# A change to a kernel

A Trainium2 kernel in raw Bass. Each change is traced through the code before it is run; then its result is given, and at the end why.

## The inputs

From the reference program:

~~~python
D_MODEL = 1024
BATCH = 1
SEQ = 256
DEPTH = 2
N_A_LAYERS = DEPTH // 2
N_B_LAYERS = DEPTH - N_A_LAYERS
A_HEADS = 16
A_HEAD_DIM = D_MODEL // A_HEADS
MOBA_BLOCK = 256
MOBA_TOPK = 3
MOBA_QCHUNK = 64
B_HEADS = 8
B_HEAD_DIM = D_MODEL // (2 * B_HEADS)
B_QBLOCK = 128
D_FF = 128 * (-(-8 * D_MODEL // (3 * 128)))
CONV_WIDTH = 3
ROPE_THETA = 500000.0
ROPE_FRACTION = 4
LN_EPS = 1e-5
SUBLN_EPS = 1e-5
DEEPNORM_ALPHA = (2 * DEPTH) ** 0.25
DEEPNORM_BETA = (8 * DEPTH) ** -0.25
kernel_name = "yoco_moba_diffattn_convffn_deepnorm"
_drawn_inputs = setup_inputs
def setup_inputs(seed: int = 0) -> dict:
    key = jax.random.key(seed)
    ks = jax.random.split(key, 16)
    D = D_MODEL
    f32 = jnp.float32
    nrm = lambda k, shape, s: jax.random.normal(k, shape, f32) * s
    x = jax.random.normal(ks[0], (BATCH, SEQ, D), f32)
    offsets = jax.random.randint(ks[1], (BATCH, 1), 0, 1024, dtype=jnp.int32)
    positions = offsets + jnp.arange(SEQ, dtype=jnp.int32)[None, :]
    qkv_scale = jnp.concatenate([jnp.ones((2 * D,), f32), jnp.full((D,), DEEPNORM_BETA, f32)])
    a_w_qkv = nrm(ks[2], (N_A_LAYERS, D, 3 * D), D ** -0.5) * qkv_scale
    a_w_o = nrm(ks[3], (N_A_LAYERS, D, D), D ** -0.5 * DEEPNORM_BETA)
    kv_scale = jnp.concatenate([jnp.ones((D,), f32), jnp.full((D,), DEEPNORM_BETA, f32)])
    w_kv_shared = nrm(ks[4], (D, 2 * D), D ** -0.5) * kv_scale
    b_w_q = nrm(ks[5], (N_B_LAYERS, D, D), D ** -0.5)
    b_w_o = nrm(ks[6], (N_B_LAYERS, D, D), D ** -0.5 * DEEPNORM_BETA)
    b_lambda = nrm(ks[7], (N_B_LAYERS, 4, B_HEAD_DIM), 0.1)
    b_subln_g = 1.0 + nrm(ks[8], (N_B_LAYERS, 2 * B_HEAD_DIM), 0.02)
    ln_g = 1.0 + nrm(ks[9], (DEPTH, 2, D), 0.02)
    ln_b = nrm(ks[10], (DEPTH, 2, D), 0.02)
    ffn_w_in = nrm(ks[11], (DEPTH, D, 2 * D_FF), D ** -0.5)
    ffn_conv_w = nrm(ks[12], (DEPTH, CONV_WIDTH, D_FF), CONV_WIDTH ** -0.5)
    ffn_conv_b = nrm(ks[13], (DEPTH, D_FF), 0.01)
    ffn_w_out = nrm(ks[14], (DEPTH, D_FF, D), D_FF ** -0.5 * DEEPNORM_BETA)
    return {"x": x, "positions": positions, "a_w_qkv": a_w_qkv, "a_w_o": a_w_o,
            "w_kv_shared": w_kv_shared, "b_w_q": b_w_q, "b_w_o": b_w_o,
            "b_lambda": b_lambda, "b_subln_g": b_subln_g, "ln_g": ln_g, "ln_b": ln_b,
            "ffn_w_in": ffn_w_in, "ffn_conv_w": ffn_conv_w, "ffn_conv_b": ffn_conv_b,
            "ffn_w_out": ffn_w_out}
def setup_inputs(seed=0):
    import zlib
    import numpy as np
    out = dict(_drawn_inputs(seed))
    spreads = {}
    factors = {'b_subln_g': 23.923, 'ffn_conv_b': 8.0}
    for name, (base, spread) in spreads.items():
        noise = np.random.default_rng([zlib.crc32(name.encode()), seed]).standard_normal(out[name].shape)
        drawn = base * np.exp(spread * noise) if base else spread * noise
        out[name] = __import__('jax').numpy.asarray(drawn.astype(out[name].dtype))
    for name, factor in factors.items():
        out[name] = (out[name] * factor).astype(out[name].dtype)
    return out
~~~

## The kernel

This version passes the check below. Parts that the changes do not touch are left out, as marked.

~~~python
import math
from contextlib import ExitStack
import concourse.bass as bass
import numpy as np
from concourse import mybir
F32 = mybir.dt.float32
F32R = mybir.dt.float32r
I32 = mybir.dt.int32
ALU = mybir.AluOpType
ACT = mybir.ActivationFunctionType
AX = mybir.AxisListType
P = 128
RAW_RING = 3
RING = 4
CHUNK = 2048
FIRST = 3
PIECES = 4
WARM_UP = (6, 2, 2)
X_ORDER = (0, 2, 1, 3)
BATCH, MOVED = 4, 14
HIDDEN = 4
MOVE_AHEAD = 6
COLUMNS = ((0, 0), (1, 0), (0, 1), (1, 1), (2, 0), (2, 1))
MASKED = -1e30
SUM_EPS = 1e-5
ROPE_THETA = 500000.0
TWO_PI = 2.0 * math.pi
ROUND = 1.5 * 2.0 ** 23
def two_pi_pieces():
    rest, pieces = TWO_PI, []
    for _ in range(3):
        e = math.floor(math.log2(rest)) - 11
        piece = math.floor(rest / 2.0 ** e) * 2.0 ** e
        pieces.append(piece)
        rest -= piece
    return pieces
STEPS = {
# ... lines 38 to 63 left out
PV_GROUPS = ((0, 1, 2, 3), (4, 5, 6, 7), (8, 9, 10, 11), (12, 13), (14, 15))
PAIR_GROUP = [n for n, heads in enumerate(PV_GROUPS) for _ in heads[::2]]
LAG = {"move": 3.0, "prob_move": 3.0}
TURN_FILLS = ("probT", "outT")
LANDING, FIRST_LANDING = (6.2, 5.6), {3: 9.5, 4: 12.5, 5: 15.5}
HOP = (0.57, 0.11)
PATIENCE = (
# ... lines 71 to 75 left out
TAKES = (
# ... lines 77 to 82 left out
def column(mat, g):
    return COLUMNS.index((mat, g))
def rank(cg):
    return sum(mat < 2 for mat, _ in COLUMNS[:cg])
def mixer_schedule(layer, first_chunk):
    A = layer == 0
    after = {}
    def add(step, *needs):
        after[step] = [n for n in needs if n in after]
    chunk = lambda cg, kt: first_chunk + 2 * cg + kt // 4
    ahead = [] if A else [("proj", 1, kt, 0) for kt in range(4)]
    if A:
        products = [("proj", 0, kt, st) for kt in range(8) for st in range(2)]
    else:
        products = [("proj", 0, kt, 0) for kt in range(8)] + ahead + [("proj", 0, kt, 1) for kt in range(8)]
    products += [("proj", 1, kt, st) for kt in range(4) for st in range(2) if ("proj", 1, kt, st) not in ahead]
    products += [("proj", 1, kt, st) for kt in range(4, 8) for st in range(2)]
    products += [("proj", cg, 4 * h + k, st) for cg in range(2, 6) for h in range(2) for st in range(2) for k in range(4)]
    products += [("wo", kt, st, half) for st in range(2) for half in range(2) for kt in range(4)]
    products += [("wo", kt, 0, half) for two in ((4, 5), (6, 7)) for half in range(2) for kt in two]
    products += [("wo", kt, 1, half) for kt in range(4, 6) for half in range(2)]
    products += [("wo", kt, 1, half) for half in range(2) for kt in range(6, 8)]
# ... lines 105 to 125 left out
    for cg, (mat, g) in enumerate(COLUMNS):
        for st in range(2):
# ... lines 128 to 178 left out
    for kt in range(8):
        for st in range(2):
# ... lines 181 to 235 left out
        engine, takes = STEPS[step[0]]
# ... lines 237 to 250 left out
        elif step[0] in ("qkT_out", "probT_out") or not A and step[0] == "out_lo":
            turn_bank_free = end[step]
    return order
def yoco_trunk(nc, x, positions, a_w_qkv, a_w_o, w_kv_shared, b_w_q, b_w_o, b_lambda, b_subln_g,
               ln_g, ln_b, ffn_w_in, ffn_conv_w, ffn_conv_b, ffn_w_out, out):
    SEQ, D = x.shape[1], x.shape[2]
    LAYERS = ln_g.shape[0]
    DFF = ffn_w_out.shape[1]
    ST, KT = SEQ // P, D // P
    FT = DFF // P
    GROUPS = FT // 2
    HALF = D // 2
    ALPHA = (2 * LAYERS) ** 0.25
    SCALE = 64 ** -0.5
    LAMBDA_INIT = 0.8 - 0.6 * math.exp(-0.3 * (LAYERS // 2))
    ROT = 8
    assert (SEQ, D, LAYERS, FT % 2) == (256, 1024, 2, 0)
    QKV_CHUNKS, WO_CHUNKS = 12, 4
    LAYER_CHUNKS = QKV_CHUNKS + WO_CHUNKS + 3 * GROUPS
    CHUNKS = LAYERS * LAYER_CHUNKS
    MAPS = 16
    POOL_SPLITS = {}
    for layer in range(LAYERS):
# ... lines 274 to 278 left out
    POOL_PARTS = [part for n in range(2 * LAYERS) for st in range(ST) for parts in POOL_SPLITS.get((n, st), ([], [])) for part in parts]
    POOL_CHUNKS = sorted({c for c, _ in POOL_PARTS})
    SHARED = LAYER_CHUNKS + 1
    BY_HALVES = [QKV_CHUNKS + WO_CHUNKS + 1, LAYER_CHUNKS, SHARED, LAYER_CHUNKS + QKV_CHUNKS + WO_CHUNKS + 1]
    def pool_count(c, half):
        return POOL_PARTS.index((c, half)) + 1
    def by_vector(c):
        return (c, 1) not in POOL_PARTS
# ... lines 287 to 290 left out
    def second_behind(i):
        if i == GROUPS - 1:
            return [GROUPS - 4, GROUPS - 3]
        return [i - 3] if i >= 3 else []
# ... lines 295 to 298 left out
    def ffn_chunk(layer, i, which):
        return layer * LAYER_CHUNKS + QKV_CHUNKS + WO_CHUNKS + ffn_order.index((i, which))
    IN_CHUNKS = {ffn_chunk(layer, i, h) for layer in range(LAYERS) for i in range(GROUPS) for h in range(2)}
    def raw_count(c):
        return sum(32 if n in IN_CHUNKS else 16 for n in range(c % RAW_RING, c + 1, RAW_RING))
    ffn_moves_ahead = {}
    for layer in range(LAYERS):
# ... lines 306 to 308 left out
    for layer in range(LAYERS):
# ... lines 310 to 317 left out
    def turned_column(layer, n):
        return [c for c in COLUMNS if c[0] < 2][n % 4], layer + n // 4
    def x_position(n, f):
        return X_ORDER.index(f) if n == 0 else f
    def pairs_of(n):
        return slice(PV_GROUPS[n][0] // 2, PV_GROUPS[n][-1] // 2 + 1)
    def pair_cols(n):
        pairs = len(PV_GROUPS[n]) // 2
        return group_bank(n)[:, 0:pairs * SEQ].rearrange("p (k q) -> p k q", k=pairs)
    def group_bank(n):
        return turn_bank if n == len(PV_GROUPS) - 1 else out_bank
    def proj_bank(cg, st):
        return wide[2 + st] if cg == 1 else wide[st]
    with ExitStack() as ctx:
        def sb(name, shape, dt=F32):
            return ctx.enter_context(nc.sbuf_tensor(name, shape, dt))
        def sem(name):
            return ctx.enter_context(nc.semaphore(name))
        raw = [sb(f"raw{s}", [P, CHUNK]) for s in range(RAW_RING)]
# ... lines 337 to 345 left out
        v_rows = sb("v_rows", [P, ST, D])
        oT_hi = sb("oT_hi", [P, KT, SEQ], F32R)
        oT_lo = sb("oT_lo", [P, KT, SEQ], F32R)
        zeros = oT_hi[:, 0:2, :].rearrange('p a q -> p (a q)')
        hT_hi = [oT_hi[:, 2 * b:2 * b + 2, :] for b in range(HIDDEN)]
        hT_lo = [oT_lo[:, 2 * b:2 * b + 2, :] for b in range(HIDDEN)]
        masked = sb("masked", [P, 2, 3 * P])
        probs = sb("probs", [P, 4, 3 * P])
        probsT = sb("probsT", [P, 4, 3 * P])
        probsT_A = [probsT[:, :, :].rearrange("p s k -> p (s k)"), spare[:, :]]
        neg_max = sb("neg_max", [P, 4, ST])
        sums = sb("sums", [P, 4, ST])
        recips = sb("recips", [P, 4, ST])
        head_rows = spare[:, 0:2 * SEQ].rearrange("p (a q) -> p a q", a=2)
        head_out = spare[:, 2 * SEQ:3 * SEQ].rearrange("p (s d) -> p s d", s=ST)
        squares = spare[:, 3 * SEQ:4 * SEQ].rearrange("p (s d) -> p s d", s=ST)
        mean_sq = sb("mean_sq", [P, 2, ST])
        rms_inv = sb("rms_inv", [P, 2, ST])
        conv = headT[0][:, 0:2, :]
# ... lines 365 to 406 left out
        def bank(name):
            return ctx.enter_context(nc.psum_tensor(name, [P, 512], F32))
# ... lines 409 to 412 left out
        side = [score_bank[0], score_bank[1], turn_bank, out_bank]
# ... lines 414 to 416 left out
        hi_done, lo_done, chunk_used = sem("hi_done"), sem("lo_done"), sem("chunk_used")
        x_in = [sem(f"x_in{f}") for f in range(2 * ST)]
        pos_in, small_in, norm_in, out_stored = sem("pos_in"), sem("small_in"), sem("norm_in"), sem("out_stored")
        consts_done = sem("consts_done")
        angle_done, sines_done, lam_dot_done, lam_exp_done = (
            sem("angle_done"), sem("sines_done"), sem("lam_dot_done"), sem("lam_exp_done"))
        pool_step, dve_step = sem("pool_step"), sem("dve_step")
        xT_filled, xhi_done, xlo_done = sem("xT_filled"), sem("xhi_done"), sem("xlo_done")
        x_pair_filled = sem("x_pair_filled")
        x_pair_hi_done, x_pair_lo_done = sem("x_pair_hi_done"), sem("x_pair_lo_done")
        cols_filled, cols_drained = sem("cols_filled"), sem("cols_drained")
        first_half_done, proj_drained, rope_done = sem("first_half_done"), sem("proj_drained"), sem("rope_done")
        turn_filled, turn_drained, turned_done = sem("turn_filled"), sem("turn_drained"), sem("turned_done")
        prob_turned, prob_moved = sem("prob_turned"), [sem(f"prob_moved{n}") for n in range(2)]
        moved = {(mat, g): sem(f"moved_{'qk'[mat]}{g}") for mat in range(2) for g in range(2)}
        scores_done, max_done, exp_done, norm_done = (
            sem("scores_done"), sem("max_done"), sem("exp_done"), sem("norm_done"))
        pv_done, squares_done, eps_done, mean_sq_done, rms_done, head_done = (
            sem("pv_done"), sem("squares_done"), sem("eps_done"), sem("mean_sq_done"), sem("rms_done"), sem("head_done"))
# ... lines 436 to 441 left out
        piece_in = [sem(f"piece_in{q}") for q in range(PIECES - 1)]
        hi_pieces, lo_pieces, pool_lo_done = sem("hi_pieces"), sem("lo_pieces"), sem("pool_lo_done")
# ... lines 444 to 446 left out
        def carried(part):
            return in_moved.rearrange("p a (j s t) -> p j s a t", j=4, s=ST)[:, part]
        def by_quarters(tile):
            return tile.rearrange("p (s a t) -> p s a t", s=ST, a=4)
        block = ctx.enter_context(nc.Block())
        @block.sync
        def _(sp):
            def load_x(f):
                st, half = divmod(f, 2)
                cols = slice(half * HALF, (half + 1) * HALF)
                sp.dma_start(xs[:, st, cols], x[0, st * P:(st + 1) * P, cols]).then_inc(x_in[f], 16)
            def load_small():
                sp.dma_start(lam_in[:, :, :], bass.AP(tensor=b_lambda.tensor, offset=b_lambda.offset,
                                                          ap=[[0, P], [64, 4], [1, 64]])
                               ).then_inc(small_in, 16)
                sp.dma_start(sub_g[:, :], b_subln_g[0].rearrange("(p o) -> p o", o=1)).then_inc(small_in, 16)
                for layer in range(LAYERS):
                    sp.dma_start(conv_rows[0:3 * FT, layer, :],
                                   ffn_conv_w[layer].rearrange("t (j p) -> (t j) p", p=P)).then_inc(small_in, 16)
                    sp.dma_start(conv_rows[3 * FT:4 * FT, layer, :],
                                   ffn_conv_b[layer].rearrange("(j p) -> j p", p=P)).then_inc(small_in, 16)
            load_x(0)
            def move(layer, cg):
                mat, g = COLUMNS[cg]
                sp.wait_ge(turned_done, 4 * layer + rank(cg) + 1)
                for a in range(4):
                    into = headT[1][:, 4 * g + a, :] if mat else headT[0][:, 4 * g:4 * g + 4, 64 * a:64 * a + 64]
                    sp.dma_start(into,
                                 turned[32 * a:32 * a + 32, rank(cg) % 2, :, :]).then_inc(moved[mat, g], 16)
            def prob_move(n):
                maps = min(BATCH, MOVED - BATCH * n)
                sp.wait_ge(prob_turned, BATCH * n + maps)
                if n == 1:
                    sp.wait_ge(prob_moved[0], 64)
                elif n >= 2:
                    sp.wait_ge(pv_done, BATCH * (n - 1))
                for a in range(4):
                    part = slice(a * maps * 3 * 32, (a + 1) * maps * 3 * 32)
                    sp.dma_start(probsT_A[n % 2][:, part],
                                 prob_stage[n][32 * a:32 * a + 32].rearrange("p b s k q -> p b (s k q)")
                                 ).then_inc(prob_moved[n % 2], 16)
            def in_move(layer, i):
                t = GROUPS * layer + i
                sp.wait_ge(in_turned, ST * t + ST)
                for a in range(4):
                    sp.dma_start(in_moved[:, a, :], turned[32 * a:32 * a + 32, t % 2, :, :]).then_inc(in_carried, 16)
            def load(c, *parts):
                if c in ffn_moves_ahead:
# ... lines 495 to 497 left out
                        move(layer, n)
                    else:
                        prob_move(n)
                if c >= RAW_RING and not by_vector(c - RAW_RING):
                    sp.wait_ge(pool_lo_done, pool_count(c - RAW_RING, 1))
                    if c - RAW_RING == SHARED:
                        sp.wait_ge(shared_lo_done, 1)
                elif c >= RAW_RING:
                    sp.wait_ge(lo_done, c - RAW_RING + 1)
                slot = c % RAW_RING
                for into, src in parts:
                    sp.dma_start(into(raw[slot][:, :]), src).then_inc(raw_in[slot], 16)
            for layer in range(LAYERS):
                base = layer * LAYER_CHUNKS
                for cg, (mat, g) in enumerate(COLUMNS):
                    if layer == 0:
                        w, col = a_w_qkv[0], mat * D + g * HALF
                    else:
                        w, col = (b_w_q[0], g * HALF) if mat == 0 else (w_kv_shared, (mat - 1) * D + g * HALF)
                    for h in range(2):
                        c = base + 2 * cg + h
                        src = w[4 * P * h:4 * P * (h + 1), col:col + HALF].rearrange("(k p) n -> p k n", p=P)
                        if c == 0:
                            for q in range(PIECES):
                                sp.dma_start(raw[c][:, q * HALF:(q + 1) * HALF],
                                             src[:, q, :]).then_inc(piece_in[q] if q < PIECES - 1 else raw_in[c], 16)
                                if q == 0:
                                    load_x(X_ORDER[1])
                            load_x(X_ORDER[2])
                            load_x(X_ORDER[3])
                        elif c < FIRST:
                            sp.dma_start(raw[c][:, 0:CHUNK // 2].rearrange("p (k n) -> p k n", k=2),
                                         src[:, 0:2, :]).then_inc(first_in[c], 16)
                            sp.dma_start(raw[c][:, CHUNK // 2:CHUNK].rearrange("p (k n) -> p k n", k=2),
                                         src[:, 2:4, :]).then_inc(raw_in[c], 16)
                        else:
# ... lines 534 to 543 left out
                def load_in(i):
                    for h in range(2):
                        load(ffn_chunk(layer, i, h),
                             *[(lambda r, w=w: r.rearrange("p (k w n) -> p k w n", k=4, w=2)[:, :, w, :],
                                w_in[:, 4 * h:4 * h + 4, w * DFF + i * 2 * P:w * DFF + (i + 1) * 2 * P]) for w in range(2)])
                def load_out(i):
                    load(ffn_chunk(layer, i, 2), (lambda r: r.rearrange("p (k n) -> p k n", k=2), w_out[:, 2 * i:2 * i + 2, :]))
# ... lines 551 to 559 left out
            for st in range(ST):
                for half in range(2):
                    cols = slice(half * HALF, (half + 1) * HALF)
                    sp.wait_ge(norm_x_done, 4 * (2 * LAYERS - 1) + 2 * st + half + 1)
                    sp.dma_start(out[0, st * P:(st + 1) * P, cols], xs[:, st, cols]).then_inc(out_stored, 16)
            sp.wait_ge(out_stored, 16 * 2 * ST)
        @block.gpsimd
        def _(pool):
# ... lines 568 to 575 left out
            def pool_link(ins):
                n_links[0] += 1
                ins.then_inc(pool_step, 1)
                pool.wait_ge(pool_step, n_links[0])
# ... lines 580 to 614 left out
            def pool_split_lo(c, half):
                if half == 0 and c in BY_HALVES:
                    pool.wait_ge(half_hi_done, BY_HALVES.index(c) + 1)
                else:
                    pool.wait_ge(hi_done, c + 1)
                part = slice(half * CHUNK // 2, (half + 1) * CHUNK // 2)
                nc.gpsimd.tensor_tensor(w_lo[c % RING][:, part], raw[c % RAW_RING][:, part],
                                        w_hi[c % RING][:, part].bitcast(F32), ALU.subtract).then_inc(pool_lo_done, 1)
            def load_norm(n):
                if n:
                    pool.wait_ge(norm_x_done, 4 * n)
                for tile, src in ((gain, ln_g), (shift, ln_b)):
                    pool.dma_start(tile[:, :], bass.AP(tensor=src.tensor, offset=src.offset + n * D,
                                                       ap=[[0, P], [1, D]])).then_inc(norm_in, 16)
# ... lines 629 to 661 left out
        def _(act):
# ... lines 663 to 665 left out
            def split_hi(c, half=None):
                if c >= CHUNKS:
                    return
                part = slice(0, CHUNK) if half is None else slice(half * CHUNK // 2, (half + 1) * CHUNK // 2)
                act.wait_ge(raw_in[c % RAW_RING], raw_count(c))
                if c >= RING:
                    act.wait_ge(chunk_used, c - RING + 1)
                ins = nc.scalar.activation(w_hi[c % RING][:, part], raw[c % RAW_RING][:, part], ACT.Copy)
                if half != 0:
                    ins.then_inc(hi_done, 1)
                elif c in BY_HALVES:
                    ins.then_inc(half_hi_done, 1)
            def xT_hi_part(n, fills=range(4)):
                for f in fills:
                    st, half = divmod(f, 2)
                    if n % 2 and f == 2:
                        act.wait_ge(x_pair_filled, n // 2 + 1)
                        nc.scalar.activation(xT_hi[:, 0:2, P:2 * P], side[2][:, 0:2 * P].rearrange("p (k q) -> p k q", k=2),
                                             ACT.Copy).then_inc(x_pair_hi_done, 1)
                        act.wait_ge(xT_filled, 4 * n + 3)
                        nc.scalar.activation(xT_hi[:, 2:4, P:2 * P], side[0][:, 0:2 * P].rearrange("p (k q) -> p k q", k=2),
                                             ACT.Copy).then_inc(xhi_done, 1)
                        continue
                    act.wait_ge(xT_filled, 4 * n + x_position(n, f) + 1)
                    nc.scalar.activation(xT_hi[:, 4 * half:4 * half + 4, st * P:(st + 1) * P],
                                         side[f][:, :].rearrange("p (k q) -> p k q", k=4),
                                         ACT.Copy).then_inc(xhi_done, 1)
            def first_piece(c, q):
                if c == 0:
                    act.wait_ge(piece_in[q] if q < PIECES - 1 else raw_in[c], 16)
                else:
                    act.wait_ge(first_in[c] if q < PIECES // 2 else raw_in[c], 16)
                part = slice(q * CHUNK // PIECES, (q + 1) * CHUNK // PIECES)
                nc.scalar.activation(w_hi[c][:, part], raw[c][:, part], ACT.Copy).then_inc(
                    hi_pieces if q < PIECES - 1 else hi_done, 1)
            for c in range(FIRST):
                for q in range(PIECES):
                    if c == 0 and q < 2:
                        xT_hi_part(0, X_ORDER[q:q + 1])
                    elif c == 1 and q == 0:
                        xT_hi_part(0, X_ORDER[2:4])
                    first_piece(c, q)
            act.wait_ge(angle_done, 1)
            nc.scalar.activation(sines[:, 0], angle[:, :, :], ACT.Sin)
            nc.scalar.activation(sines[:, 1], angle[:, :, :], ACT.Sin, scale=0.5).then_inc(sines_done, 1)
            for layer in range(LAYERS):
                base = layer * LAYER_CHUNKS
                for kind, m, *rest in schedule[layer]["ACT"]:
                    if kind == "split_hi":
                        split_hi(m, rest[0])
                    elif kind == "drain":
# ... lines 717 to 722 left out
                        dst = rows[mat][:, st, :] if mat < 2 else v_rows[:, st, g * HALF:(g + 1) * HALF]
                        nc.scalar.activation(dst, proj_bank(m, st)[:, :], ACT.Copy).then_inc(proj_drained, 1)
                    elif kind == "exp":
                        if layer == 0 and m == 0:
# ... lines 727 to 748 left out
                    elif kind == "probT_out":
                        act.wait_ge(turn_filled, fill_of[(layer, "probT", m)] + 1)
                        act.wait_ge(pv_done, MAPS + m - 1 if layer else 2 * BATCH)
                        into = probsT[:, m % 2, :] if layer else spare[:, m % BATCH * 3 * P:(m % BATCH + 1) * 3 * P]
                        nc.scalar.activation(into, turn_bank[:, 0:3 * P], ACT.Copy).then_inc(turn_drained, 1)
                    elif kind == "pv_out":
                        act.wait_ge(pv_done, MAPS + m + 1)
                        if m >= 2:
                            act.wait_ge(head_done, m - 1)
                        nc.scalar.activation(head_rows[:, m % 2, :], out_bank[:, 0:SEQ],
                                             ACT.Copy).then_inc(head_rows_done, 1)
                    elif kind == "square":
                        act.wait_ge(head_rows_done, m + 1)
# ... lines 762 to 765 left out
                    elif kind == "out_hi" and layer == 0:
                        act.wait_ge(pv_done, PV_GROUPS[m][-1] + 1)
                        nc.scalar.activation(oT_hi[:, pairs_of(m), :], pair_cols(m), ACT.Copy).then_inc(ohi_done, 1)
                    elif kind == "out_hi":
                        act.wait_ge(turn_filled, fill_of[(1, "outT", m)] + 1)
# ... lines 771 to 777 left out
                def taps(i):
                    t = GROUPS * layer + i
                    act.wait_ge(in_carried, 64 * (t + 1))
                    for tt in range(2):
                        if t > 0:
                            act.wait_ge(conv_done, 2 * t + tt - 1)
                        nc.scalar.activation(by_quarters(up[:, tt, :]), carried(tt), ACT.Copy)
                        nc.scalar.activation(by_quarters(conv[:, tt, :]), carried(tt), ACT.Identity,
                                             scale=conv_cols[:, layer, 2 * FT + 2 * i + tt:2 * FT + 2 * i + tt + 1],
                                             bias=conv_cols[:, layer, 3 * FT + 2 * i + tt:3 * FT + 2 * i + tt + 1]
                                             ).then_inc(tap_done, 1)
                def make_gelu(i):
                    t = GROUPS * layer + i
                    for tt in range(2):
                        act.wait_ge(conv_done, 2 * t + tt + 1)
                        if t > 0:
                            act.wait_ge(hidden_done, 2 * t + tt - 1)
                        nc.scalar.activation(gelu[:, tt, :], conv[:, tt, :], ACT.Gelu_apprx_tanh).then_inc(gelu_done, 1)
                def make_h_hi(i):
                    for tt in range(2):
                        act.wait_ge(hidden_done, 2 * (GROUPS * layer + i) + tt + 1)
                        if tt == 0 and i >= HIDDEN:
                            act.wait_ge(chunk_used, ffn_chunk(layer, i - HIDDEN, 2) + 1)
                        nc.scalar.activation(hT_hi[i % HIDDEN][:, tt, :], hidden[:, tt, :], ACT.Copy).then_inc(hhi_done, 1)
                for i in range(GROUPS):
                    split_hi(ffn_chunk(layer, i, 0) + RING)
# ... lines 804 to 832 left out
        def _(dve):
            steps = {"n": 0}
            def link(ins):
                steps["n"] += 1
                ins.then_inc(dve_step, 1)
                dve.wait_ge(dve_step, steps["n"])
            def split_lo(c, half=None):
# ... lines 840 to 844 left out
                else:
                    dve.wait_ge(hi_done, c + 1)
                count = 1
                if c in POOL_CHUNKS and half == 1:
# ... lines 849 to 856 left out
            def split_shared_lo():
                part = slice(0, CHUNK // 2)
                dve.wait_ge(half_hi_done, BY_HALVES.index(SHARED) + 1)
                nc.vector.tensor_tensor(w_lo[SHARED % RING][:, part], raw[SHARED % RAW_RING][:, part],
                                        w_hi[SHARED % RING][:, part].bitcast(F32), ALU.subtract).then_inc(shared_lo_done, 1)
            def xT_lo_part(n, fills):
                for f in fills:
                    if n % 2 and f == 2:
                        for pair, lo_done_now in enumerate((x_pair_lo_done, xlo_done)):
                            tiles = slice(2 * pair, 2 * pair + 2)
                            dve.wait_ge(*((x_pair_hi_done, n // 2 + 1) if pair == 0 else (xhi_done, 4 * n + 3)))
                            nc.vector.tensor_tensor(xT_lo[:, tiles, P:2 * P],
                                                    side[2 - 2 * pair][:, 0:2 * P].rearrange("p (k q) -> p k q", k=2),
                                                    xT_hi[:, tiles, P:2 * P].bitcast(F32), ALU.subtract).then_inc(lo_done_now, 1)
                        continue
                    dve.wait_ge(xhi_done, 4 * n + x_position(n, f) + 1)
                    st, half = divmod(f, 2)
                    part = (slice(None), slice(4 * half, 4 * half + 4), slice(st * P, (st + 1) * P))
                    nc.vector.tensor_tensor(xT_lo[part], side[f][:, :].rearrange("p (k q) -> p k q", k=4),
                                            xT_hi[part].bitcast(F32), ALU.subtract).then_inc(xlo_done, 1)
            def residual(n, st, half):
                add_residual(n, st, half)
                statistics(st, half)
            def statistics(st, half):
                nc.vector.bn_stats(stats[:, st, half, :], xs[:, st, half * HALF:(half + 1) * HALF]).then_inc(stats_done, 1)
            def add_residual(n, st, half):
                part = xs[:, st, half * HALF:(half + 1) * HALF]
                if (st, half) == (1, 1):
                    dve.wait_ge(chunk_used, (n // 2) * LAYER_CHUNKS + (QKV_CHUNKS + WO_CHUNKS if n % 2 == 0
                                                                       else LAYER_CHUNKS))
                else:
                    dve.wait_ge(y_done, 3 * n + 2 * st + half + 1)
                link(nc.vector.scalar_tensor_tensor(part, part, ALPHA, wide[2 * st + half][:, :], ALU.mult, ALU.add))
# ... lines 890 to 902 left out
                    return
                link(last)
                dve.wait_ge(std_done, ST * n + st + 1)
                for half in range(2):
                    cols = slice(half * HALF, (half + 1) * HALF)
                    nc.vector.scalar_tensor_tensor(xs[:, st, cols], xs[:, st, cols], std_inv[:, st:st + 1],
                                                   shift[:, cols], ALU.mult, ALU.add).then_inc(norm_x_done, 1)
            nc.vector.memset(zeros[:, :].bitcast(F32), 0.0).then_inc(zeros_done, 1)
            def first_piece(c, q):
                dve.wait_ge(*((hi_pieces, (PIECES - 1) * c + q + 1) if q < PIECES - 1 else (hi_done, c + 1)))
                part = slice(q * CHUNK // PIECES, (q + 1) * CHUNK // PIECES)
                nc.vector.tensor_tensor(w_lo[c][:, part], raw[c][:, part], w_hi[c][:, part].bitcast(F32),
                                        ALU.subtract).then_inc(lo_pieces if q < PIECES - 1 else lo_done, 1)
            for c in range(FIRST):
                for q in range(PIECES):
                    if c == 0 and q < 2:
                        xT_lo_part(0, X_ORDER[q:q + 1])
                    elif c == 1 and q == 0:
                        xT_lo_part(0, X_ORDER[2:4])
                    first_piece(c, q)
            dve.wait_ge(sines_done, 1)
            link(nc.vector.tensor_tensor(small[:, :, :], sines[:, 1], sines[:, 1], ALU.mult))
            for h in range(2):
                nc.vector.tensor_scalar(cos2[:, :, h * ROT:(h + 1) * ROT], small[:, :, :], -2.0, 1.0, ALU.mult, ALU.add)
                last = nc.vector.tensor_scalar(sin2[:, :, h * ROT:(h + 1) * ROT], sines[:, 0], 2.0 * h - 1.0, None,
                                               ALU.mult)
            link(last)
            dve.wait_ge(consts_done, 5)
            for layer in range(LAYERS):
# ... lines 932 to 940 left out
                            def over_heads(table, a, b):
                                return table[:, st, a:b].unsqueeze(1).broadcast_to([P, KT, b - a])
# ... lines 943 to 1058 left out
                def turn_in(i, st):
                    t = GROUPS * layer + i
                    dve.wait_ge(*((in_rows_done, t + 1) if st == 0 else (chunk_used, ffn_chunk(layer, i, 1) + 1)))
                    if st == 0 and t >= 2:
                        dve.wait_ge(in_carried, 64 * (t - 1))
                    bank = (wide[0:2] if i == 0 else in_banks[(i - 1) % 2])[st]
                    into = turned[:, t % 2, :, :].rearrange("p b (j s t) -> p b j s t", j=4, s=ST)
                    nc.vector.transpose(into[:, :, :, st, :], bank[:, :].rearrange("p (j f b) -> p b j f", j=4, b=4)
                                        ).then_inc(in_turned, 1)
                def make_hidden(i, tt):
                    t = GROUPS * layer + i
                    dve.wait_ge(gelu_done, 2 * t + tt + 1)
                    if t > 0:
                        dve.wait_ge(hhi_done, 2 * t + tt - 1)
                    nc.vector.tensor_tensor(by_quarters(hidden[:, tt, :]), by_quarters(gelu[:, tt, :]), carried(2 + tt),
                                            ALU.mult).then_inc(hidden_done, 1)
                def make_h_lo(i, tt):
                    dve.wait_ge(hhi_done, 2 * (GROUPS * layer + i) + tt + 1)
                    nc.vector.tensor_tensor(hT_lo[i % HIDDEN][:, tt, :], hidden[:, tt, :],
                                            hT_hi[i % HIDDEN][:, tt, :].bitcast(F32), ALU.subtract).then_inc(hlo_done, 1)
                def add_taps(i):
                    for tt in range(2):
                        dve.wait_ge(tap_done, 2 * (GROUPS * layer + i) + tt + 1)
                        link(nc.vector.scalar_tensor_tensor(conv[:, tt, 1:SEQ], up[:, tt, 0:SEQ - 1],
                                                            conv_cols[:, layer, FT + 2 * i + tt:FT + 2 * i + tt + 1],
                                                            conv[:, tt, 1:SEQ], ALU.mult, ALU.add))
                        nc.vector.scalar_tensor_tensor(conv[:, tt, 2:SEQ], up[:, tt, 0:SEQ - 2],
                                                       conv_cols[:, layer, 2 * i + tt:2 * i + tt + 1],
                                                       conv[:, tt, 2:SEQ], ALU.mult, ALU.add).then_inc(conv_done, 1)
                for i in range(GROUPS):
                    turn_in(i, 0)
# ... lines 1090 to 1137 left out
        def _(pe):
            def product(dst, a_hi, a_lo, b_hi, b_lo, start, stop):
                nc.tensor.matmul(dst, a_hi, b_hi, start=start, stop=False, skip_group_check=True)
                nc.tensor.matmul(dst, a_hi, b_lo, start=False, stop=False, skip_group_check=True)
                return nc.tensor.matmul(dst, a_lo, b_hi, start=False, stop=stop, skip_group_check=True)
            def x_transposes(n, fills=range(4)):
                for f in fills:
                    st, half = divmod(f, 2)
                    if n == 0:
                        pe.wait_ge(x_in[f], 16)
                        pe.wait_ge(consts_done, 1)
                    else:
                        pe.wait_ge(norm_x_done, 4 * (n - 1) + f + 1)
                    for k in range(4):
                        into = side[f][:, k * P:(k + 1) * P]
                        if n % 2 and f == 2:
                            into = side[2 - k // 2 * 2][:, k % 2 * P:(k % 2 + 1) * P]
                        last = nc.tensor.transpose(into, xs[:, st, (4 * half + k) * P:(4 * half + k + 1) * P], ident[:, :])
                        if n % 2 and f == 2 and k == 1:
                            last.then_inc(x_pair_filled, 1)
                    last.then_inc(xT_filled, 1)
            pe.wait_ge(zeros_done, 1)
            for n, products in enumerate(WARM_UP):
                for _ in range(products):
                    nc.tensor.matmul(wide[3][:, :], zeros[:, 0:P], zeros[:, :], start=True, stop=True)
                if n < 2:
                    x_transposes(0, X_ORDER[n:n + 1])
            for layer in range(LAYERS):
                base = layer * LAYER_CHUNKS
                for kind, m, *rest in schedule[layer]["PE"]:
                    j = MAPS * layer + m
                    if kind == "proj":
                        cg, (kt, st) = m, rest
                        c = base + 2 * cg + kt // 4
                        if layer and (cg, kt, st) in ((0, 0, 0), (1, 0, 0)):
                            x_transposes(2 * layer, (1,) if cg == 0 else (2, 3))
                        if layer == 0 and (cg, kt, st) == (0, 2, 1):
                            x_transposes(0, X_ORDER[2:4])
                        if cg == 0 and kt % 4 == 0:
                            pe.wait_ge(xlo_done, 8 * layer + x_position(2 * layer, 2 * st + kt // 4) + 1)
                        if c < FIRST and kt % 4 < PIECES - 1:
                            pe.wait_ge(lo_pieces, (PIECES - 1) * c + kt % 4 + 1)
                        elif c == SHARED and kt % 4 == 0:
                            pe.wait_ge(shared_lo_done, 1)
                        elif (c, kt % 4 // 2) in POOL_PARTS:
                            if kt % 2 == 0:
                                pe.wait_ge(pool_lo_done, pool_count(c, kt % 4 // 2))
                        elif c == SHARED + 1:
                            if kt % 2 == 0:
                                pe.wait_ge(lo_done, c + 1)
                        elif c < FIRST or kt % 4 == 0:
# ... lines 1189 to 1199 left out
                    elif kind == "scores":
# ... lines 1201 to 1211 left out
                        def heads_of(r, tile):
                            kT = headT[1][r, 4 * g:4 * g + 4, :].rearrange("p a (t c) -> p t a c", t=4)[:, tile % 4]
                            if layer == 0 and 2 * tile < MOVED:
                                kT = kT.rearrange("p a (n i) -> p n a i", i=8)
                                kT = [kT[:, 0:4], kT]
                            else:
                                kT = kT.rearrange("p a (s q) -> p s a q", s=ST)
                                kT = [kT[:, 0], kT]
                            return headT[0][r, tile, :].rearrange("p (n s) -> p s n", s=ST), kT
                        heads = [(slice(64 * (h % 2), 64 * (h % 2) + 64), 2 * m + h // 2, score_banks[h]) for h in range(4)]
                        for two in (heads[0:2], heads[2:4]):
# ... lines 1223 to 1225 left out
                            for r, tile, scores in two:
                                qT, kT = heads_of(r, tile)
                                nc.tensor.matmul(scores[:, P:3 * P], qT[:, 1, :], kT[1], start=True,
                                                 stop=True).then_inc(scores_done, 1)
                    elif kind == "probT":
                        n = fill_of[(layer, "probT", m)]
# ... lines 1232 to 1238 left out
                    elif kind == "pv":
# ... lines 1240 to 1248 left out
                        if layer == 0:
# ... lines 1250 to 1259 left out
                            for n, head in enumerate(PV_GROUPS[m][::2]):
# ... lines 1261 to 1267 left out
                                for h in range(2):
                                    col = 64 * (head + h)
                                    nc.tensor.matmul(part[h][:, P:SEQ], v_rows[:, 1, col:col + 64],
                                                     turned_probs[:, (head + h) % 4, 2], start=False, stop=True,
                                                     skip_group_check=True).then_inc(pv_done, 1)
                        else:
                            pT = probsT[:, m % 2, :]
# ... lines 1275 to 1371 left out
_INS = ["x", "positions", "a_w_qkv", "a_w_o", "w_kv_shared", "b_w_q", "b_w_o", "b_lambda", "b_subln_g", "ln_g",
        "ln_b", "ffn_w_in", "ffn_conv_w", "ffn_conv_b", "ffn_w_out"]
def kernel(**inputs):
# ... lines 1375 to 1378 left out
    for name in _INS:
        a = np.ascontiguousarray(inputs[name])
        arrays[f"in_{name}"] = a
        args.append(nc.dram_tensor(f"in_{name}", a.shape, mybir.dt.from_np(a.dtype), kind="ExternalInput").ap())
    shape = inputs["x"].shape
    args.append(nc.dram_tensor("out_0", shape, F32, kind="ExternalOutput").ap())
# ... lines 1385 to 1388 left out
~~~

## The check

Each version is built for the chip and then run in the instruction-level simulator with its race detector on. The run must end, and the outputs must be finite and agree with the reference within bounds. A version can fail by a data race, a semaphore race, a deadlock, NaN or inf, wrong values, a read of memory that it has not written, or a refusal by the build. The simulator fills memory that was never written with NaN and refuses most reads of bytes that still belong to an earlier tile. The race detector takes semaphore waits and drains, with what follows from them, as order. Queue order serves between TensorE's matmuls and transposes, except in the row-tile case below; on another engine it does not order a compute instruction's write after an earlier compute instruction's read, whatever the distance. It also counts as data races, when nothing orders them, two engines on one PSUM bank and 32-partition quadrant, reads included; two matmuls from different row tiles of one tiling mode into one bank and quadrant; and two Pool instructions in which different Q7 cores both read or both write the same 16 partitions, the cores being counted from each operand's start partition. A wait on an engine's compute instruction covers its earlier compute instructions. Most reads of SBUF or PSUM bytes last written under another tensor's name are refused, padding included.

## Change 1, to the kernel above

~~~diff
--- before.py
+++ after.py
@@ -15,7 +15,7 @@
 CHUNK = 2048
 FIRST = 3
 PIECES = 4
-WARM_UP = (6, 2, 2)
+WARM_UP = (5, 2)
 X_ORDER = (0, 2, 1, 3)
 BATCH, MOVED = 4, 14
 HIDDEN = 4
@@ -92,7 +92,8 @@
     chunk = lambda cg, kt: first_chunk + 2 * cg + kt // 4
     ahead = [] if A else [("proj", 1, kt, 0) for kt in range(4)]
     if A:
-        products = [("proj", 0, kt, st) for kt in range(8) for st in range(2)]
+        products = [("proj", 0, kt, st) for kt, st in ((0, 0), (1, 0), (2, 0), (0, 1), (1, 1), (2, 1), (3, 0), (3, 1))]
+        products += [("proj", 0, kt, st) for kt in range(4, 8) for st in range(2)]
     else:
         products = [("proj", 0, kt, 0) for kt in range(8)] + ahead + [("proj", 0, kt, 1) for kt in range(8)]
     products += [("proj", 1, kt, st) for kt in range(4) for st in range(2) if ("proj", 1, kt, st) not in ahead]
@@ -352,6 +353,7 @@
         masked = sb("masked", [P, 2, 3 * P])
         probs = sb("probs", [P, 4, 3 * P])
         probsT = sb("probsT", [P, 4, 3 * P])
+        first_xT = probs[:, 0, 0:SEQ]
         probsT_A = [probsT[:, :, :].rearrange("p s k -> p (s k)"), spare[:, :]]
         neg_max = sb("neg_max", [P, 4, ST])
         sums = sb("sums", [P, 4, ST])
@@ -423,6 +425,7 @@
         pool_step, dve_step = sem("pool_step"), sem("dve_step")
         xT_filled, xhi_done, xlo_done = sem("xT_filled"), sem("xhi_done"), sem("xlo_done")
         x_pair_filled = sem("x_pair_filled")
+        first_xT_done, first_raw_used = sem("first_xT_done"), sem("first_raw_used")
         x_pair_hi_done, x_pair_lo_done = sem("x_pair_hi_done"), sem("x_pair_lo_done")
         cols_filled, cols_drained = sem("cols_filled"), sem("cols_drained")
         first_half_done, proj_drained, rope_done = sem("first_half_done"), sem("proj_drained"), sem("rope_done")
@@ -504,6 +507,8 @@
                         sp.wait_ge(shared_lo_done, 1)
                 elif c >= RAW_RING:
                     sp.wait_ge(lo_done, c - RAW_RING + 1)
+                if c == RAW_RING:
+                    sp.wait_ge(first_raw_used, 1)
                 slot = c % RAW_RING
                 for into, src in parts:
                     sp.dma_start(into(raw[slot][:, :]), src).then_inc(raw_in[slot], 16)
@@ -521,7 +526,7 @@
                             for q in range(PIECES):
                                 sp.dma_start(raw[c][:, q * HALF:(q + 1) * HALF],
                                              src[:, q, :]).then_inc(piece_in[q] if q < PIECES - 1 else raw_in[c], 16)
-                                if q == 0:
+                                if q == 1:
                                     load_x(X_ORDER[1])
                             load_x(X_ORDER[2])
                             load_x(X_ORDER[3])
@@ -698,12 +703,20 @@
                 part = slice(q * CHUNK // PIECES, (q + 1) * CHUNK // PIECES)
                 nc.scalar.activation(w_hi[c][:, part], raw[c][:, part], ACT.Copy).then_inc(
                     hi_pieces if q < PIECES - 1 else hi_done, 1)
-            for c in range(FIRST):
+            def copy_first_xT(st):
+                act.wait_ge(xT_filled, x_position(0, 2 * st) + 1)
+                nc.scalar.activation(first_xT[:, st * P:(st + 1) * P], side[2 * st][:, 0:P], ACT.Copy).then_inc(first_xT_done, 1)
+            copy_first_xT(0)
+            xT_hi_part(0, X_ORDER[0:1])
+            first_piece(0, 1)
+            first_piece(0, 2)
+            copy_first_xT(1)
+            xT_hi_part(0, X_ORDER[1:2])
+            first_piece(0, 3)
+            for c in range(1, FIRST):
                 for q in range(PIECES):
-                    if c == 0 and q < 2:
-                        xT_hi_part(0, X_ORDER[q:q + 1])
-                    elif c == 1 and q == 0:
-                        xT_hi_part(0, X_ORDER[2:4])
+                    if c == 1 and q < 2:
+                        xT_hi_part(0, X_ORDER[2 + q:3 + q])
                     first_piece(c, q)
             act.wait_ge(angle_done, 1)
             nc.scalar.activation(sines[:, 0], angle[:, :, :], ACT.Sin)
@@ -909,16 +922,19 @@
                                                    shift[:, cols], ALU.mult, ALU.add).then_inc(norm_x_done, 1)
             nc.vector.memset(zeros[:, :].bitcast(F32), 0.0).then_inc(zeros_done, 1)
             def first_piece(c, q):
-                dve.wait_ge(*((hi_pieces, (PIECES - 1) * c + q + 1) if q < PIECES - 1 else (hi_done, c + 1)))
+                dve.wait_ge(*((hi_pieces, (PIECES - 1) * c + q) if q < PIECES - 1 else (hi_done, c + 1)))
                 part = slice(q * CHUNK // PIECES, (q + 1) * CHUNK // PIECES)
                 nc.vector.tensor_tensor(w_lo[c][:, part], raw[c][:, part], w_hi[c][:, part].bitcast(F32),
                                         ALU.subtract).then_inc(lo_pieces if q < PIECES - 1 else lo_done, 1)
-            for c in range(FIRST):
+            xT_lo_part(0, X_ORDER[0:1])
+            first_piece(0, 1)
+            first_piece(0, 2)
+            xT_lo_part(0, X_ORDER[1:2])
+            first_piece(0, 3)
+            for c in range(1, FIRST):
                 for q in range(PIECES):
-                    if c == 0 and q < 2:
-                        xT_lo_part(0, X_ORDER[q:q + 1])
-                    elif c == 1 and q == 0:
-                        xT_lo_part(0, X_ORDER[2:4])
+                    if c == 1 and q < 2:
+                        xT_lo_part(0, X_ORDER[2 + q:3 + q])
                     first_piece(c, q)
             dve.wait_ge(sines_done, 1)
             link(nc.vector.tensor_tensor(small[:, :, :], sines[:, 1], sines[:, 1], ALU.mult))
@@ -1160,8 +1176,8 @@
             for n, products in enumerate(WARM_UP):
                 for _ in range(products):
                     nc.tensor.matmul(wide[3][:, :], zeros[:, 0:P], zeros[:, :], start=True, stop=True)
-                if n < 2:
-                    x_transposes(0, X_ORDER[n:n + 1])
+                if n == 0:
+                    x_transposes(0, X_ORDER[0:1])
             for layer in range(LAYERS):
                 base = layer * LAYER_CHUNKS
                 for kind, m, *rest in schedule[layer]["PE"]:
@@ -1171,12 +1187,22 @@
                         c = base + 2 * cg + kt // 4
                         if layer and (cg, kt, st) in ((0, 0, 0), (1, 0, 0)):
                             x_transposes(2 * layer, (1,) if cg == 0 else (2, 3))
+                        if layer == 0 and (cg, kt, st) == (0, 2, 0):
+                            x_transposes(0, X_ORDER[1:2])
                         if layer == 0 and (cg, kt, st) == (0, 2, 1):
                             x_transposes(0, X_ORDER[2:4])
-                        if cg == 0 and kt % 4 == 0:
+                        if layer == 0 and cg == 0 and kt == 0:
+                            pe.wait_ge(first_xT_done, st + 1)
+                            pe.wait_ge(piece_in[0], 16)
+                            last = nc.tensor.matmul(proj_bank(cg, st)[:, :], first_xT[:, st * P:(st + 1) * P], raw[c][:, 0:HALF],
+                                                    start=True, stop=False, skip_group_check=True)
+                            if st == 1:
+                                last.then_inc(first_raw_used, 1)
+                            continue
+                        if cg == 0 and (kt == 1 if layer == 0 and kt < 4 else kt % 4 == 0):
                             pe.wait_ge(xlo_done, 8 * layer + x_position(2 * layer, 2 * st + kt // 4) + 1)
                         if c < FIRST and kt % 4 < PIECES - 1:
-                            pe.wait_ge(lo_pieces, (PIECES - 1) * c + kt % 4 + 1)
+                            pe.wait_ge(lo_pieces, (PIECES - 1) * c + kt % 4)
                         elif c == SHARED and kt % 4 == 0:
                             pe.wait_ge(shared_lo_done, 1)
                         elif (c, kt % 4 // 2) in POOL_PARTS:
~~~

### Trace

1. The diff, hunk by hunk.
 - `WARM_UP` goes from (6, 2, 2) to (5, 2), affecting bank `wide[3]`.
 - The layer-0 product list for column 0 is reordered for kt 0..3.
 - `first_xT` is a view of `probs[:, 0, 0:256]`, F32.
 - Semaphores `first_xT_done` and `first_raw_used` are new.
 - `load` adds a wait at c == 3.
 - SP issues `load_x(2)` after piece 1 instead of piece 0.
 - ACT gains `copy_first_xT`, drops piece 0 of chunk 0, and reorders.
 - DVE drops piece 0 of chunk 0, lowers the `hi_pieces` threshold by one, and reorders.
 - PE moves the f=2 transposes to product (0,2,0), and does kt=0 of column 0 as one plain F32 matmul per st. It also shifts the `xlo_done` wait to kt=1 and lowers the `lo_pieces` threshold by one.

2. Piece counters. `hi_pieces` is incremented by ACT for q < 3. Chunk 0 now runs q=1, 2 (counts 1, 2), and q=3 goes to `hi_done`. Chunk 1 gives 3, 4, 5 and chunk 2 gives 6, 7, 8. The DVE wait is `(PIECES - 1) * c + q`: c=0 q=1 gives 1, c=0 q=2 gives 2, c=1 q=0 gives 3, c=2 q=2 gives 8. Every threshold equals the right piece's count. `lo_pieces` follows the same sequence on DVE. The PE wait `(PIECES - 1) * c + kt % 4` gives 1 for kt=1, 2 for kt=2, 3 for kt=4 and 6 for column 1 kt=0 (c=2). Each counter has one incrementing engine, so no wait can be met by a different source.

3. Does anything still read piece 0 of `w_hi[0]` or `w_lo[0]`, now unwritten? The only printed reader would be product (0, 0, st) of layer 0, and that branch ends in `continue` after its own matmul. Chunk 4 reuses slot 0 and is split afresh. Column 1 kt=0 has c=2, a different slot. The uninitialised bytes are not consumed.

4. PE order at the start. Five warm-ups, `x_transposes(0, (0,))` into `side[0]` raising `xT_filled` to 1, then two warm-ups.
 - (0,0) waits `first_xT_done` 1 and `piece_in[0]` 16.
 - (1,0) waits `xlo_done` at `x_position(0,0)+1` = 1 and `lo_pieces` 1.
 - (2,0) first transposes f=2 (`xT_filled` 2), then waits `lo_pieces` 2.
 - (0,1) waits `first_xT_done` 2.
 - (1,1) waits `xlo_done` at `X_ORDER.index(2)+1` = 2.
 - (2,1) first transposes f=1, 3 (`xT_filled` 4).
 - (3,0) and (3,1) take the last piece's wait. The tail of that branch, lines 1189 to 1199, is left out.

5. Can these meet in a cycle? ACT runs copy 0 (`xT_filled` 1), hi f=0, pieces 1 and 2, copy 1 (`xT_filled` 2), hi f=2, piece 3. DVE runs lo f=0, pieces 1 and 2, lo f=2, piece 3. Copy 1 needs the f=2 transposes, which PE issues after (1,0). That product needs only lo f=0 and piece 1, both before copy 1 in ACT's order. (0,1) needs copy 1, whose transposes are already issued. There is no cycle here.

6. Chunk 1. ACT runs hi f=1 (`xT_filled` 3), piece (1,0), hi f=3 (`xT_filled` 4), then piece (1,1) onwards. DVE mirrors it. PE (4,0) waits `xlo_done` at index(1)+1 = 3 and `lo_pieces` 3. (4,1) waits `xlo_done` 4. The transposes for both were issued before (2,1), so these waits are reachable. `X_ORDER[2 + q:3 + q]` gives 1 then 3, matching the DVE waits 3 and 4 on `xhi_done`.

7. Is the moved `xlo_done` wait early enough? For st=0 it precedes (1,0), and for st=1 it precedes (1,1). These are the first reads of `xT_hi` and `xT_lo` for each st, because kt=0 reads `first_xT`. Later kt=2, 3 sit behind it on PE. Column 1's kt=0 reads tile 0 of `xT_hi`, which `xT_hi_part` still fills.

8. The new matmul's data. `first_xT[:, st*128:...]` receives `side[2*st][:, 0:128]`: tile k=0 of half 0 for rows st, transposed. `raw[0][:, 0:512]` is piece q=0, the weight rows 0..127. The product is the kt=0 term in full. Operands are both F32 in SBUF, 128 stationary columns and 512 moving columns, into one 2 KiB bank. The Trainium skill's tensor engine page allows 512 moving columns and FP32 accumulation in PSUM.

9. Accumulation. The Trainium skill's PSUM page says a first matmul clears the bank's bits and overwrites, and later ones add. `start=True` is on the kt=0 matmul into `wide[st]`, one group per bank, and it precedes kt=1 for each st in the new order. The call giving `start` for kt ≥ 1 is left out. It passed with eight kt per bank, so a start flag beyond kt=0 would have dropped terms. Interleaving st 0 and 1 does not mix banks `wide[0]` and `wide[1]`.

10. Raw slot reuse. Could the load of chunk 3 overwrite `raw[0]` under the new PE read? The load waits `lo_done` 1 for pieces 1..3, then `first_raw_used` 1. That increment is on the st=1 matmul, and a wait on it covers the st=0 matmul. PE also waited `piece_in[0]`, so the first DMA's write is ordered before the second. SP cannot block PE's inputs: all four `load_x` and chunk 0's pieces are issued before c=3.

11. Bank conflicts. `copy_first_xT(0)` reads `side[0]` and `copy_first_xT(1)` reads `side[2]`, both before ACT's hi copy of the same bank. DVE touches that bank only after the matching `xhi_done`, and that wait covers the earlier ACT copy. PE meanwhile writes another bank. Later PE users of `side[0]` and `side[2]` come after PE has waited `xlo_done`, hence after both readers.

12. `first_xT` against the later life of `probs`. The exp step writes `probs` after scores. Its waits are left out (lines 727 to 748). Exp values depend on `scores_done`, incremented by PE long after both kt=0 matmuls, so waiting for scores or for the max derived from them orders the overwrite after PE's reads. Does some other view of `probs` get written early, such as a constant or a loaded row? Lines 337 to 345, 365 to 406 and 580 to 614 are left out, so that cannot be tested. No printed line does it.

13. The `continue` skips whatever stood after the product in lines 1189 to 1199. `chunk_used` for chunk 0 has to follow its last reader, (3,1), which is still last in the new order. A wait there for a bank at kt=0 of column 0 in layer 0 would have no earlier drain to wait for. Warm-ups write only `wide[3]`, and fewer of them alter no count. SBUF does not grow, and two semaphores are added.

14. Weighing. Counters, order, slot reuse and bank ownership all agree on the printed lines. The riskiest new access is PE's direct read of `raw[0][:, 0:HALF]`, closed by `sp.wait_ge(first_raw_used, 1)`. Next is the borrowed `probs` slice, resting on the dependence of exp on scores. The residual doubt is an unseen early user of `probs`. The forecast is that this version should pass.

Verdict before the run: it passes the check (chance of passing: 87 in 100).

### Result

The version passed the check. It also gave the right result on a Trainium2 chip.

## Why change 1 passed

A near version failed with a data race:

~~~text
PsumBankConflict: PSUM bank conflict (core 0): Activation READ(score0) and the earlier DVE READ(score0) both use PSUM bank 4, partitions 0-31, and nothing orders them: the earlier instruction is DVE instruction #2 and engine Activation is only synchronized with DVE instructions through #1.
Prior Instruction I-1772 : DVE TensorCopy wait:S[xT_filled]>=1 out=[dt.float32@probs_set:[[1536, 128], [1, 128]]] in=[dt.float32@score0_set:[[512, 128], [1, 128]]]  update:S[first_xT_done]++1
[cut]
~~~

From that version to this one:

~~~diff
--- before.py
+++ after.py
@@ -704,7 +704,12 @@
                 nc.scalar.activation(w_hi[c][:, part], raw[c][:, part], ACT.Copy).then_inc(
                     hi_pieces if q < PIECES - 1 else hi_done, 1)
+            def copy_first_xT(st):
+                act.wait_ge(xT_filled, x_position(0, 2 * st) + 1)
+                nc.scalar.activation(first_xT[:, st * P:(st + 1) * P], side[2 * st][:, 0:P], ACT.Copy).then_inc(first_xT_done, 1)
+            copy_first_xT(0)
             xT_hi_part(0, X_ORDER[0:1])
             first_piece(0, 1)
             first_piece(0, 2)
+            copy_first_xT(1)
             xT_hi_part(0, X_ORDER[1:2])
             first_piece(0, 3)
@@ -922,12 +927,7 @@
                 nc.vector.tensor_tensor(w_lo[c][:, part], raw[c][:, part], w_hi[c][:, part].bitcast(F32),
                                         ALU.subtract).then_inc(lo_pieces if q < PIECES - 1 else lo_done, 1)
-            def copy_first_xT(st):
-                dve.wait_ge(xT_filled, x_position(0, 2 * st) + 1)
-                nc.vector.tensor_copy(first_xT[:, st * P:(st + 1) * P], side[2 * st][:, 0:P]).then_inc(first_xT_done, 1)
-            copy_first_xT(0)
             xT_lo_part(0, X_ORDER[0:1])
             first_piece(0, 1)
             first_piece(0, 2)
-            copy_first_xT(1)
             xT_lo_part(0, X_ORDER[1:2])
             first_piece(0, 3)
~~~

The easiest place to break was the new reader of the transpose banks. `copy_first_xT` and `xT_hi_part` both start on `xT_filled` and both read `side[2 * st]`. In the passing version both stand on ACT, so no two engines read the bank at once. DVE's subtraction from the same bank first does `dve.wait_ge(xhi_done, ...)`. That increment comes from an ACT compute instruction behind the copy, and a wait on an engine's compute instruction covers its earlier compute ones.

The near version put the copy on DVE as `nc.vector.tensor_copy`, behind `xT_filled` alone. ACT's read of `score0` was likely the one in `xT_hi_part(0, X_ORDER[0:1])`; the cut message does not print that instruction. ACT knew DVE only through #1, likely the `zeros` memset reached by way of PE, while the copy was #2. The check counts two engines on one bank and quadrant, when nothing orders them, as a race, reads included. The Trainium skill's PSUM page reports the same for ScalarE and VectorE reads on trn2.

The other new risk, PE reading `raw[0]` directly, is held by `pe.wait_ge(piece_in[0], 16)` and, before the slot is refilled, `sp.wait_ge(first_raw_used, 1)`. A version without those lines was not run.

The trace in hindsight. The forecast was right. Step 11 decided it: both copies precede ACT's hi copy, and `xhi_done` covers them for DVE. Step 14 ranked the `raw[0]` read as riskiest, while the near run failed on the bank.

Step 5 is false in "both before copy 1 in ACT's order": lo f=0 and the lo of piece 1 are DVE work. ACT holds only their inputs, hi f=0 and piece 1, before copy 1. The conclusion of no cycle stands. The recounted thresholds of steps 2, 4 and 6 hold.

Steps 4, 9, 12 and 13 leaned on left-out lines. The pass settles for this check that start flags, early uses of `probs` and the skipped tail do no harm; the given chip result is right as well.

To carry over. When a change adds a second reader of a PSUM bank, check whether it sits on another engine than the first reader behind the same producer semaphore. If so, and the two share a 32-partition quadrant, a wait must order the two reads; if it shares the engine, check that later engines wait on a compute instruction at or behind it.
